# Attention blocks: earlier transpose and pickup of the next key block, query pickup ahead of the gate, and the last weight tile of each slab split at the tail of the preceding block

A Trainium2 kernel in raw Bass, reviewed for correctness before it was run.

## The reference

~~~python
import numpy as np
import jax, jax.numpy as jnp
from jax import lax
D_MODEL = 1024
BATCH = 1
SEQ = 1024
DEPTH = 1
N_META = 16
CHUNK = 128
PAD = CHUNK - N_META
RET_HEADS = 4
RET_QK_DIM = 128
RET_V_DIM = 256
SWA_Q_HEADS = 16
SWA_KV_HEADS = 4
SWA_GROUP = SWA_Q_HEADS // SWA_KV_HEADS
SWA_HEAD_DIM = 64
SWA_WINDOW = 128
D_FF = 4 * D_MODEL
EPS = 1e-6
RET_QK_W = RET_HEADS * RET_QK_DIM
RET_V_W = RET_HEADS * RET_V_DIM
SWA_Q_W = SWA_Q_HEADS * SWA_HEAD_DIM
SWA_KV_W = SWA_KV_HEADS * SWA_HEAD_DIM
IN_SPLITS = (RET_QK_W, RET_QK_W, RET_V_W, RET_V_W, SWA_Q_W, SWA_KV_W, SWA_KV_W, D_MODEL, D_MODEL)
D_IN = 2 * RET_QK_W + 2 * RET_V_W + SWA_Q_W + 2 * SWA_KV_W + 2 * D_MODEL
kernel_name = 'hybrid_retention_swa_block'
def rms_norm(x, g):
    xf = x.astype(jnp.float32)
    y = xf * lax.rsqrt(jnp.mean(xf * xf, axis=-1, keepdims=True) + EPS)
    return (y * g.astype(jnp.float32)).astype(x.dtype)
def retention(q, k, v):
    B, Lp = q.shape[0], q.shape[1]
    nb = Lp // CHUNK
    log_gamma = jnp.log1p(-(2.0 ** (-5.0 - jnp.arange(RET_HEADS, dtype=jnp.float32))))
    idx = jnp.arange(CHUNK, dtype=jnp.float32)
    diff = idx[:, None] - idx[None, :]
    intra = jnp.where(diff >= 0, jnp.exp(log_gamma[:, None, None] * jnp.maximum(diff, 0.0)), 0.0)
    q_decay = jnp.exp(log_gamma[:, None] * (idx + 1.0))[:, :, None]
    k_decay = jnp.exp(log_gamma[:, None] * (CHUNK - 1.0 - idx))[:, :, None]
    chunk_decay = jnp.exp(log_gamma * CHUNK)[:, None, None]
    k = k * (RET_QK_DIM ** -0.5)
    to_chunks = lambda t: t.reshape(B, nb, CHUNK, RET_HEADS, t.shape[-1]).transpose(1, 0, 3, 2, 4)
    qc, kc, vc = to_chunks(q), to_chunks(k), to_chunks(v)
    def step(state, inp):
        qn, kn, vn = inp
        s = jnp.einsum('bhqd,bhkd->bhqk', qn, kn) * intra
        o = (jnp.einsum('bhqk,bhkv->bhqv', s, vn)
             + jnp.einsum('bhqd,bhdv->bhqv', qn * q_decay, state))
        state = chunk_decay * state + jnp.einsum('bhkd,bhkv->bhdv', kn * k_decay, vn)
        return state, o
    state0 = jnp.zeros((B, RET_HEADS, RET_QK_DIM, RET_V_DIM), jnp.float32)
    _, o = lax.scan(step, state0, (qc, kc, vc))
    return o.transpose(1, 0, 3, 2, 4).reshape(B, Lp, RET_HEADS, RET_V_DIM).astype(q.dtype)
def sliding_window_attention(q, k, v, q_norm_g, k_norm_g, sinks):
    B, Lp = q.shape[0], q.shape[1]
    nb = Lp // CHUNK
    q = rms_norm(q, q_norm_g) * (SWA_HEAD_DIM ** -0.5)
    k = rms_norm(k, k_norm_g)
    qb = jnp.moveaxis(q.reshape(B, nb, CHUNK, SWA_KV_HEADS, SWA_GROUP, SWA_HEAD_DIM), 1, 0)
    kb = k.reshape(B, nb, CHUNK, SWA_KV_HEADS, SWA_HEAD_DIM)
    vb = v.reshape(B, nb, CHUNK, SWA_KV_HEADS, SWA_HEAD_DIM)
    shift = lambda t: jnp.pad(t, ((0, 0), (1, 0), (0, 0), (0, 0), (0, 0)))[:, :-1]
    k_band = jnp.moveaxis(jnp.concatenate([shift(kb), kb], axis=2), 1, 0)
    v_band = jnp.moveaxis(jnp.concatenate([shift(vb), vb], axis=2), 1, 0)
    k_meta = k[:, PAD:CHUNK]
    v_meta = v[:, PAD:CHUNK]
    slopes = (2.0 ** (-8.0 * jnp.arange(1, SWA_Q_HEADS + 1, dtype=jnp.float32) / SWA_Q_HEADS)
              ).reshape(SWA_KV_HEADS, SWA_GROUP)[:, :, None, None]
    sink = sinks.astype(jnp.float32).reshape(SWA_KV_HEADS, SWA_GROUP)[:, :, None, None]
    is_meta = jnp.arange(N_META + 2 * CHUNK) < N_META
    def block(args):
        qn, kn, vn, n = args
        t = n * CHUNK + jnp.arange(CHUNK)
        s = jnp.concatenate([PAD + jnp.arange(N_META), (n - 1) * CHUNK + jnp.arange(2 * CHUNK)])
        dist = t[:, None] - s[None, :]
        valid = (dist >= 0) & (is_meta[None, :] | ((dist < SWA_WINDOW) & (s[None, :] >= CHUNK)))
        keys = jnp.concatenate([k_meta, kn], axis=1)
        vals = jnp.concatenate([v_meta, vn], axis=1)
        scores = (jnp.einsum('bqhgd,bkhd->bhgqk', qn, keys).astype(jnp.float32)
                  - slopes * dist.astype(jnp.float32))
        scores = jnp.where(valid, scores, -jnp.inf)
        m = jnp.maximum(jnp.max(scores, axis=-1, keepdims=True), sink)
        p = jnp.exp(scores - m)
        probs = p / (jnp.sum(p, axis=-1, keepdims=True) + jnp.exp(sink - m))
        return jnp.einsum('bhgqk,bkhd->bqhgd', probs.astype(vals.dtype), vals)
    out = lax.map(block, (qb, k_band, v_band, jnp.arange(nb, dtype=jnp.int32)))
    return jnp.moveaxis(out, 0, 1).reshape(B, Lp, SWA_Q_W)
def mixer_layer(h, mix_norm_g, w_in, ret_norm_g, q_norm_g, k_norm_g, sinks, w_ret_branch, w_swa_branch, w_out):
    B, L = h.shape[0], h.shape[1]
    Lp = L + PAD
    hn = rms_norm(h, mix_norm_g)
    proj = hn @ w_in
    split_points = np.cumsum(IN_SPLITS)[:-1].tolist()
    rq, rk, rv, rg, sq, sk, sv, gr, gs = jnp.split(proj, split_points, axis=-1)
    pad = lambda t, nh: jnp.pad(t, ((0, 0), (PAD, 0), (0, 0))).reshape(B, Lp, nh, -1)
    y_ret = retention(pad(rq, RET_HEADS), pad(rk, RET_HEADS), pad(rv, RET_HEADS))[:, PAD:]
    y_ret = rms_norm(y_ret, ret_norm_g).reshape(B, L, RET_V_W) * jax.nn.silu(rg)
    y_swa = sliding_window_attention(pad(sq, SWA_Q_HEADS), pad(sk, SWA_KV_HEADS), pad(sv, SWA_KV_HEADS),
                                     q_norm_g, k_norm_g, sinks)[:, PAD:]
    merged = (jax.nn.sigmoid(gr) * (y_ret @ w_ret_branch)
              + jax.nn.sigmoid(gs) * (y_swa @ w_swa_branch))
    return merged @ w_out
def setup_inputs(seed: int = 0) -> dict:
    key = jax.random.key(seed)
    ks = jax.random.split(key, 16)
    f = jnp.float32
    nrm = lambda k, shape, scale: jax.random.normal(k, shape, f) * scale
    return {
        'x': nrm(ks[0], (BATCH, SEQ, D_MODEL), 1.0),
        'meta_tokens': nrm(ks[1], (N_META, D_MODEL), 1.0),
        'mix_norm_g': 1.0 + nrm(ks[2], (DEPTH, D_MODEL), 0.02),
        'w_in': nrm(ks[3], (DEPTH, D_MODEL, D_IN), D_MODEL ** -0.5),
        'ret_norm_g': 1.0 + nrm(ks[4], (DEPTH, RET_HEADS, RET_V_DIM), 0.02),
        'q_norm_g': 1.0 + nrm(ks[5], (DEPTH, SWA_HEAD_DIM), 0.02),
        'k_norm_g': 1.0 + nrm(ks[6], (DEPTH, SWA_HEAD_DIM), 0.02),
        'sinks': nrm(ks[7], (DEPTH, SWA_Q_HEADS), 0.5),
        'w_ret_branch': nrm(ks[8], (DEPTH, RET_V_W, D_MODEL), RET_V_W ** -0.5),
        'w_swa_branch': nrm(ks[9], (DEPTH, SWA_Q_W, D_MODEL), SWA_Q_W ** -0.5),
        'w_out': nrm(ks[10], (DEPTH, D_MODEL, D_MODEL), D_MODEL ** -0.5),
        'mlp_norm_g': 1.0 + nrm(ks[11], (DEPTH, D_MODEL), 0.02),
        'w_up': nrm(ks[12], (DEPTH, D_MODEL, D_FF), D_MODEL ** -0.5),
        'w_down': nrm(ks[13], (DEPTH, D_FF, D_MODEL), D_FF ** -0.5),
    }
def reference(x, meta_tokens, mix_norm_g, w_in, ret_norm_g, q_norm_g, k_norm_g, sinks,
              w_ret_branch, w_swa_branch, w_out, mlp_norm_g, w_up, w_down):
    B = x.shape[0]
    meta = jnp.broadcast_to(meta_tokens[None].astype(x.dtype), (B, N_META, D_MODEL))
    h = jnp.concatenate([meta, x], axis=1)
    for layer in range(DEPTH):
        h = h + mixer_layer(h, mix_norm_g[layer], w_in[layer], ret_norm_g[layer], q_norm_g[layer],
                            k_norm_g[layer], sinks[layer], w_ret_branch[layer], w_swa_branch[layer],
                            w_out[layer])
        hn = rms_norm(h, mlp_norm_g[layer])
        h = h + jnp.square(jax.nn.relu(hn @ w_up[layer])) @ w_down[layer]
    return h[:, N_META:]
_drawn_inputs = setup_inputs
def setup_inputs(seed=0):
    import zlib
    import numpy as np
    out = dict(_drawn_inputs(seed))
    spreads = {}
    factors = {'mix_norm_g': 3.69,
     'ret_norm_g': 8.0,
     'q_norm_g': 8.0,
     'k_norm_g': 8.0,
     'sinks': 8.0,
     'mlp_norm_g': 3.228}
    for name, (base, spread) in spreads.items():
        noise = np.random.default_rng([zlib.crc32(name.encode()), seed]).standard_normal(out[name].shape)
        drawn = base * np.exp(spread * noise) if base else spread * noise
        out[name] = __import__('jax').numpy.asarray(drawn.astype(out[name].dtype))
    for name, factor in factors.items():
        out[name] = (out[name] * factor).astype(out[name].dtype)
    return out
~~~

## The kernel before

This version passed the check below.

Parts that the change does not touch are left out, as marked.

~~~python
from contextlib import ExitStack
import numpy as np
import concourse.bass as bass
import concourse.mybir as mybir
F32 = mybir.dt.float32
F32R = mybir.dt.float32r
ALU = mybir.AluOpType
ACT = mybir.ActivationFunctionType
AX_X = mybir.AxisListType.X
P = 128
D = 1024
KT = D // P
T = 1024
NB = T // P
META = 16
SL = 512
HR, RV = 4, 256
HS, HD = 16, 64
NKEY = META + 2 * P
WKEY = NKEY + META
KEYS_OF = [slice(META, WKEY), slice(0, NKEY)]
EPS = 1e-6
FF_GROUPS = 4
COL_GR, COL_GS, COL_RG, COL_SQ, COL_KV = 4608, 5632, 2048, 3072, 4096
SLAB_B, SLAB_C, SLAB_D, SLAB_E, SLAB_F, SLAB_H = 4, 6, 9, 13, 17, 19
ACT_B, ACT_C, ACT_D, ACT_H = 32, 48, 72, 104
DVE_F, DVE_H = 32, 48
START = 1
KS_D = [[0, 1, 2], [3, 4, 5], [6, 7]]
SLOPES = [float(2.0 ** (-8.0 * (h + 1) / HS)) for h in range(HS)]
GAMMA = [1.0 - 2.0 ** (-5.0 - h) for h in range(HR)]
# ... lines 32 to 56 left out
def build(nc, x, meta, g_mix, w_in, g_ret, g_q, g_k, sinks, w_ret, w_swa, w_out, g_mlp, w_up, w_down,
          c_ident, c_mask, c_cols, c_dist, out):
    with ExitStack() as ctx:
        base = (nc.sbuf_base + 63) // 64 * 64
        O_R0, O_R1 = 0, 32768
        O_Q = 2 * KT * (T + META) * 4
        O_V = O_Q + 32768
        O_M = O_V + 32768
        O_WH = O_M + 32768
        O_WL = O_WH + KT * SL * 4
        O_RAW = O_WL + KT * SL * 4
        O_ST = O_RAW + 4 * SL * 4
        O_TB = O_ST + D * 4
        O_ID = O_TB + 2 * SL * 4
        O_SM = O_ID + P * 4
        O_X = O_SM + 1088
        def at(name, off, shape, dt=F32):
            return nc.alloc_sbuf_tensor_at(name, [P, *shape], dt, offset=base + off)
        HN = at("HN", 0, [2, KT, META + T], F32R)
        RT = at("RT", O_Q, [4, NB, SL])
        YS = [at("YS0", O_R0, [2, KT, SL], F32R), at("YS1", O_R1, [2, KT, SL], F32R)]
        YR = [at("YR0", O_Q, [2, KT, SL], F32R), at("YR1", O_R0, [2, KT, SL], F32R)]
        HN2 = [at("HN20", O_Q, [2, KT, SL], F32R), at("HN21", O_R0, [2, KT, SL], F32R)]
        H1 = at("H1", O_R1, [NB, D])
        MR = at("MR", O_M, [KT, T])
        MG = [at("MGH", O_M, [KT, T], F32R), at("MGL", O_V, [KT, T], F32R)]
        U = [at("UH", O_M, [KT, T], F32R), at("UL", O_V, [KT, T], F32R)]
        WH = at("WH", O_WH, [KT, SL], F32R)
        WL = at("WL", O_WL, [KT, SL], F32R)
        RAW = at("RAW", O_RAW, [4, SL])
        ST = at("ST", O_ST, [D])
        TB = at("TB", O_TB, [2, SL])
        IDN = at("IDN", O_ID, [P])
        SS = at("SS", O_SM, [16])
        STD = at("STD", O_SM + 64, [16])
        RSTD = at("RSTD", O_SM + 128, [16])
# ... lines 93 to 95 left out
        COLS = at("COLS", O_SM + 288, [4, HR])
        SSR = at("SSR", O_SM + 352, [NB, HR])
        SCR = at("SCR", O_SM + 480, [NB, HR])
        EPSC = at("EPSC", O_SM + 608, [1])
        SK = at("SK", O_SM + 672, [HS])
        NSK = at("NSK", O_SM + 736, [HS])
        SSM = at("SSM", O_SM + 800, [8])
        GBC = at("GBC", O_M, [D])
        XR = at("XR", O_M + 4096, [4, D])
        MRK = at("MRK", O_M + 24576, [3, SL])
        JUNK = at("JUNK", O_X, [D])
        QS = at("QS", O_M, [SL])
        KD = at("KD", O_M + 2048, [SL])
        QTR = at("QTR", O_M + 4096, [SL])
        KTR = at("KTR", O_M + 6144, [SL])
        SMK = at("SMK", O_M + 8192, [SL])
        STA = at("STA", O_M + 10240, [HR * RV])
        KDM = at("KDM", O_M + 14336, [SL])
        MASK = at("MASK", O_X + 4096, [SL])
        KV = at("KV", O_M, [NB + 1, SL])
        MKV = at("MKV", O_M + 18432, [SL])
        KST = at("KST", O_M + 21504, [2, 4, P], F32R)
        GQ = at("GQ", O_M + 30720, [HD])
        GK = at("GK", O_M + 30976, [HD])
        GQK = at("GQK", O_M + 25600, [HD])
        KNF = at("KNF", O_M + 25856, [256])
        PTS = at("PTS", O_M + 27776, [2, 4, P])
        RSW = at("RSW", O_M + 31872, [NB, 20])
        PR = at("PR", O_X, [2, 2 * NKEY])
        PTM = at("PTM", O_X + 4352, [2, P])
        DT = at("DT", O_X + 6144, [2, WKEY])
        MX = at("MX", O_X + 8576, [2, HS])
        NM = at("NM", O_X + 8704, [2, HS])
        SE = at("SE", O_X + 8832, [2, HS])
        RS = at("RS", O_X + 8960, [2, HS])
        ES = at("ES", O_X + 9088, [2, HS])
        QNF = at("QNF", O_V, [D])
        QST = at("QST", O_V + 4096, [HS, 2, HD], F32R)
        QT = at("QT", O_V + 12288, [HS, P], F32R)
        KTS = [at("KTH", O_V + 20480, [4, WKEY], F32R), at("KTL", O_V + 25088, [4, WKEY], F32R)]
        IDR = at("IDR", O_V + 29696, [P], F32R)
        MVB = at("MVB", O_V + 30720, [4, 2, HD])
        YB = at("YB", O_V, [2, D])
        GB = at("GB", O_V + 8192, [2, KT, P])
        GBR = at("GBR", O_V + 16384, [D])
        TH = at("TH", O_X, [4, SL])
        GBM = at("GBM", O_X, [D])
        TU = at("TU", O_X + 4096, [2, SL])
        JUNK2 = at("JUNK2", O_X + 4096, [D])
        B = [ctx.enter_context(nc.psum_tensor(f"bank{i}", [P, SL], F32)) for i in range(8)]
        y_raw = nc.dram_tensor("y_raw", [NB, P, 2, SL], F32, kind="Internal").ap()
        gates = nc.dram_tensor("gates", [6, 2, 4, P, SL], F32, kind="Internal").ap()
        def sem(name):
            return ctx.enter_context(nc.semaphore(name))
# ... lines 150 to 189 left out
        def _(sp):
            def load_slab(slab, source, first=False):
                for k in range(KT):
                    if not (first and k < 4):
                        sp.wait_ge(w_ready, 8 * slab + k - 3)
                    sp.dma_start(RAW[:, k % 4, :], source(k)).then_inc(raw_full[k % 4], 16)
# ... lines 196 to 207 left out
            with sp.Fori(0, 2) as c:
                load_slab(SLAB_D + c, w_cols(w_in, COL_GS + c * SL))
            with sp.Fori(0, 2) as c:
                load_slab(SLAB_D + 2 + c, w_cols(w_in, COL_RG + c * SL))
            for i, w in enumerate((w_swa, w_ret, w_out)):
                with sp.Fori(0, 2) as c:
                    load_slab(SLAB_E + 2 * i + c, w_cols(w, c * SL))
            with sp.Fori(0, FF_GROUPS) as g:
                for c in range(2):
# ... lines 217 to 227 left out
        def _(pool):
# ... lines 229 to 263 left out
            for hl in range(2):
                pool.dma_start(MVB[hl * META:(hl + 1) * META, :, hl, :],
                               MKV[0:META, 256:512].rearrange("p (g d) -> p g d", g=4)).then_inc(mvb_done, 16)
            with pool.Fori(0, 4) as pr:
                for s in range(2):
                    pool.wait_ge(sc_rdy, HS * (2 * pr + s) + START)
                    pool.dma_start(DT[:, 1 - s, :], c_dist[2 * pr + s + 1]).then_inc(dt_full[1 - s], 16)
                    for q in range(4):
                        store_gate(ACT_D + 8 * pr + 4 * s + q, 2 + pr, 4 * s + q)
            pool.wait_ge(gst_done[0], 16 * (24 + START))
            pool.wait_ge(gst_done[1], 16 * (24 + START))
# ... lines 275 to 317 left out
        def _(pe):
            for one in (qt_full, kt_full, s_full, o_full, sc_full, pv_full):
                pe.sem_inc(one, START)
            def three(bank, ahi, alo, bhi, blo, first, last, frees):
                mm = pe.matmul(bank, ahi, bhi, start=first, stop=False)
                if frees:
                    mm.then_inc(w_free, 1)
                pe.matmul(bank, alo, bhi, start=False, stop=False)
                return pe.matmul(bank, ahi, blo, start=False, stop=last)
            def step(form, bank, k, f, act, slab, opening, closing):
                if opening:
                    pe.wait_ge(w_ready, 8 * slab + k + 1)
                frees = opening and k == 0 and not (isinstance(slab, int) and slab == 0)
                hi, lo = act(k)
                if form == "S":
# ... lines 333 to 471 left out
            def attention_block(pr, s, last):
                n = 2 * pr + s
                def weave(t):
                    q = t // 3
                    j = ACT_D + 8 * pr + 4 * s + q
                    if t % 3 == 0:
                        pe.wait_ge(a_free, j - 1)
                    for k in KS_D[t % 3]:
                        mm = step("S", B[q % 2], k, q, hn_half(s), SLAB_D + pr, s == 0 and q == 0,
                                  s == 1 and q == 3)
                    if t % 3 == 2:
                        mm.then_inc(a_full, 1)
                for t in range(12):
# ... lines 485 to 507 left out
                            if hh == 0:
                                pe.wait_ge(akT_rdy, 2 * n + 4)
                            if hh >= 2:
                                pe.wait_ge(sc_rdy, HS * n + hh - 1 + START)
                            pe.matmul(B[2 + hh % 2][:, 0:NKEY], QT[:, hh, :], KTS[0][:, g, KEYS_OF[hh % 2]], start=True,
                                      stop=False)
                            pe.matmul(B[2 + hh % 2][:, 0:NKEY], QT[:, hh, :], KTS[1][:, g, KEYS_OF[hh % 2]], start=False,
                                      stop=True).then_inc(sc_full, 1)
                    if t >= 4:
                        p = t - 4
                        g = p // 2
                        vs = slice(256 + g * HD, 256 + (g + 1) * HD)
                        if p == 0:
                            pe.wait_ge(mvb_done, 32)
                        pe.wait_ge(ptv_rdy, 8 * n + p + 1 + START)
                        pe.wait_ge(ptm_rdy, 8 * n + p + 1 + START)
                        pe.wait_ge(y_rdy, 8 * n + p + START)
                        pe.matmul(B[7][:, 0:P], PTM[0:2 * META, p % 2, :],
                                  MVB[0:2 * META, g, :, :].rearrange("p a d -> p (a d)"), start=True, stop=False)
                        for hl in range(2):
                            for sl in range(2):
                                blk = n + 1 if sl == s else n
                                mm = pe.matmul(B[7][:, hl * HD:(hl + 1) * HD], PTS[:, p % 2, 2 * hl + sl, :],
                                               KV[:, blk, vs], start=False, stop=hl == 1 and sl == 1)
                        mm.then_inc(pv_full, 1)
                    if t == 10 and not last:
                        transpose_new_k(n + 1)
                    if t == 11 and not last:
                        transpose_q(n + 1)
            with pe.Fori(0, 3) as pr:
                for s in range(2):
                    attention_block(pr, s, False)
            for s in range(2):
                attention_block(3, s, s == 1)
            def transpose_yr(b):
                pe.wait_ge(ysc_rdy, b + 1)
                if b >= 1:
                    pe.wait_ge(yt_rdy, 2 * b)
                for k in range(KT):
                    mm = pe.transpose(B[2 + k // 4][:, (k % 4) * P:(k % 4 + 1) * P], ST[:, k * P:(k + 1) * P],
                                      IDN[:, :])
                    if k % 4 == 3:
                        mm.then_inc(yt_full, 1)
            def transpose_ys(b, u, bank):
                for k in range(4):
                    mm = pe.transpose(bank[:, k * P:(k + 1) * P], RT[:, u, b, k * P:(k + 1) * P], IDN[:, :])
                mm.then_inc(st_full, 1)
            pe.wait_ge(y_rdy, 8 * NB + START)
            for u in range(2):
                for b in range(4):
                    if u == 1:
                        pe.wait_ge(ysl_rdy, b + 1)
                    transpose_ys(b, u, B[2 + b])
            for j in range(32):
                branch, c, half, f = j // 16, (j // 8) % 2, (j // 4) % 2, j % 4
                slab = SLAB_E + 2 * branch + c
                if j >= 2:
                    pe.wait_ge(d_free, j - 1)
# ... lines 566 to 629 left out
        def _(act):
            for one in (meta_free, ptv_rdy):
                act.sem_inc(one, START)
            def split_hi(slab, k, first=False):
                act.wait_ge(raw_full[k % 4], 16 * (2 * slab + k // 4 + 1))
                if not first:
                    act.wait_ge(w_free, 8 * slab + k - 7)
                act.copy(WH[:, k, :], RAW[:, k % 4, :]).then_inc(w_hi, 1)
            def next_hi(slab, tiles=KT - 1):
                for k in range(tiles):
                    split_hi(slab, k)
            def square_x(b):
                rows = P if b < NB else META
# ... lines 643 to 663 left out
            for k in range(4):
                split_hi(0, k, first=True)
            hi_x(0)
            square_x(1)
            for k in range(4, KT):
                split_hi(0, k, first=True)
            for b in range(NB):
                hi_x(b + 1)
# ... lines 672 to 677 left out
            with act.Fori(1, 4) as c:
                split_hi(c, KT - 1)
                act.wait_ge(meta_full, c)
                act.copy(MRK[0:META, c - 1, :], B[6][0:META, :]).then_inc(meta_free, 1)
# ... lines 682 to 690 left out
            with act.Fori(0, 2) as it:
                for r in range(4):
# ... lines 693 to 695 left out
                    if r == 0:
                        split_hi(SLAB_B + it, KT - 1)
                    act.wait_ge(qt_full, n + 1 + START)
                    act.wait_ge(o_full, n + START)
                    act.copy(QTR[:, :], B[2][:, :]).then_inc(qT_rdy, 1)
                    tanh_gate(ACT_B + 8 * it + 2 * r, 2 * r, 4 * it + r).then_inc(a_free, 1)
                    if r == 3:
                        for k in range(4):
                            split_hi(SLAB_B + it + 1, k)
                    act.wait_ge(oraw_rdy, n + 1 + START)
                    for h in range(HR):
# ... lines 707 to 710 left out
                    if r == 3:
                        for k in range(4, KT - 1):
                            split_hi(SLAB_B + it + 1, k)
                    tanh_gate(ACT_B + 8 * it + 2 * r + 1, 2 * r + 1, 4 * it + r).then_inc(a_free, 1)
            split_hi(SLAB_C, KT - 1)
            act.wait_ge(st_rdy, NB + 1)
            act.wait_ge(meta_full, 4)
# ... lines 718 to 736 left out
            def hi_qk(n):
                act.wait_ge(qf_rdy, n + 2)
                act.wait_ge(ak_full, 2 * (n + 1))
                if not (isinstance(n, int) and n == 0):
                    act.wait_ge(aq_full, 4 * n)
                act.copy(QST[:, :, 0, :], QNF[:, :].rearrange("p (h d) -> p h d", h=HS))
                hi_k(P).then_inc(qh_rdy, 1)
            def take_q(n):
                act.wait_ge(sc_full, HS * n + START)
                for u in range(4):
                    act.wait_ge(aq_full, 4 * n + u + 1)
                    act.copy(QT[:, 4 * u:4 * u + 4, :],
                             B[2 + u][:, :].rearrange("p (k t) -> p k t", k=4)).then_inc(aqT_rdy, 1)
            for c in range(2):
                split_hi(SLAB_C + 1 + c, KT - 1)
                for b in range(NB):
                    if c == 1 and b == 5:
                        hi_qk(0)
                    if b == NB - 1:
                        next_hi(SLAB_C + 2 + c)
                    if c == 1 and b == NB - 1:
                        take_q(0)
                    act.wait_ge(a_full, ACT_C + 8 + 8 * c + b + 1)
                    act.copy(RT[:, c, b, :], B[b % 2][:, :])
                    act.wait_ge(c_red, 8 * c + b + 8)
                    act.activation(ST[:, (b % 2) * SL:(b % 2 + 1) * SL], B[b % 2][:, :], ACT.Square)\
                       .then_inc(a_free, 1)
                    if c == 0 and b == 2:
                        act.wait_ge(scr_step, 1)
                        act.activation(SCR[:, :, :], SCR[:, :, :], ACT.Sqrt, bias=EPSC[:, 0:1]).then_inc(c_std, 1)
                    if c == 1 and b == 2:
                        root(19, RSW[:, 0:2, :])
                        root(1, SSM[0:META, 0:4])
                    if c == 1 and b == 3:
                        act.wait_ge(qf_rdy, 1)
                        hi_k(META).then_inc(qh_rdy, 1)
            root(25, RSW[:, 2:NB, :])
            def attention_block(pr, s, kind, last):
                n = 2 * pr + s
                for t in range(12):
                    if t == 0 and s == 0:
                        split_hi(SLAB_D + pr, KT - 1)
                    if 3 <= t <= 10:
                        p = t - 3
                        act.wait_ge(pt_full, 8 * n + p + 1)
                        act.wait_ge(pv_full, 8 * n + max(p - 1, 0) + START)
                        act.copy(PTS[:, p % 2, :, :],
                                 B[4 + p % 2][:, :].rearrange("p (k t) -> p k t", k=4)).then_inc(ptv_rdy, 1)
                    if 2 <= t <= 9:
                        p = t - 2
                        act.wait_ge(nm_rdy, 8 * n + p + 1)
                        act.wait_ge(se_rdy, 8 * n + p + 1)
                        act.activation(ES[:, s, 2 * p:2 * p + 2], SE[:, s, 2 * p:2 * p + 2], ACT.Exp)
                        for hl in range(2):
                            hh = 2 * p + hl
                            e = act.activation(PR[:, p % 2, hl * NKEY:(hl + 1) * NKEY],
                                               PR[:, p % 2, hl * NKEY:(hl + 1) * NKEY], ACT.Exp,
                                               bias=NM[:, s, hh:hh + 1], accum_out=RS[:, s, hh:hh + 1])
                        e.then_inc(e_rdy, 1)
                    if t == 7 and not last:
                        hi_qk(n + 1)
                    if s == 1 and t >= 9:
                        for k in KS_D[t - 9]:
                            if k < KT - 1:
                                split_hi(SLAB_D + pr + 1, k)
                    if t % 3 == 2:
                        q = t // 3
                        g = tanh_gate(ACT_D + 8 * pr + 4 * s + q, 4 * s + q, 8 + 4 * pr + 2 * s + q // 2)
                        g.then_inc(a_free if kind == 0 else th_rdy, 1)
                    if t == 11 and not last:
                        take_q(n + 1)
            with act.Fori(0, 2) as pr:
                for s in range(2):
                    attention_block(pr, s, 0, False)
            for pr in (2, 3):
                for s in range(2):
                    attention_block(pr, s, 1, pr == 3 and s == 1)
            def hi_yr(b):
                for u in range(2):
                    act.wait_ge(yt_rdy, 2 * b + u + 1)
                    act.copy(YR[b // 4][:, 0, 4 * u:4 * u + 4, (b % 4) * P:(b % 4 + 1) * P],
                             TB[:, u, :].rearrange("p (k t) -> p k t", k=4)).then_inc(yh_rdy, 1)
            def hi_ys(i, b, u, bank):
                act.wait_ge(st_full, i + 1)
                act.copy(YS[b // 4][:, 0, 4 * u:4 * u + 4, (b % 4) * P:(b % 4 + 1) * P],
                         bank[:, :].rearrange("p (k t) -> p k t", k=4)).then_inc(sh_rdy, 1)
            for u in range(2):
                for b in range(4):
                    hi_ys(4 * u + b, b, u, B[2 + b])
            for j in range(32):
                if j == 0:
                    split_hi(SLAB_E, KT - 1)
                if j < 4:
                    for u in range(2):
                        hi_ys(8 + 2 * j + u, 4 + j, u, B[4 + u])
                if j % 8 == 7:
                    next_hi(SLAB_E + j // 8 + 1, KT)
                if 4 <= j < 8:
                    hi_yr(j - 4)
                elif 12 <= j < 16:
                    act.wait_ge(d_full, 12)
                    hi_yr(j - 8)
                if j >= 16:
                    i = j - 16
                    f, half = 4 * (i // 8) + i % 4, (i // 4) % 2
                    act.wait_ge(e2_sum, i + 1)
                    act.copy(MG[0][:, f, half * SL:(half + 1) * SL], TB[:, 1, :]).then_inc(e2_hi, 1)
            def hi_h(b):
                for u in range(2):
                    act.wait_ge(xt_full, 2 * (NB + 1) + 2 * b + u + 1)
                    act.copy(HN2[b // 4][:, 0, 4 * u:4 * u + 4, (b % 4) * P:(b % 4 + 1) * P],
                             B[2 + u][:, :].rearrange("p (k t) -> p k t", k=4)).then_inc(hn_hi, 1)
            def square_h(b):
                act.wait_ge(d_free, DVE_F + 8 + b + 1)
                act.activation(JUNK2[:, :], H1[:, b, :], ACT.Square, accum_out=SS2[:, b:b + 1]).then_inc(ss_rdy, 1)
                act.wait_ge(ss_rdy, NB + 1 + b + 1)
                act.activation(STD2[:, b:b + 1], SS2[:, b:b + 1], ACT.Sqrt, scale=1.0 / D,
                               bias=EPSC[:, 0:1]).then_inc(std_rdy, 1)
            next_hi(SLAB_F + 1, KT)
            for b in range(NB):
# ... lines 857 to 860 left out
                square_h(b)
            def mlp(g, last):
                for c in range(2):
                    for gi in range(8):
# ... lines 865 to 875 left out
                for c in range(2):
                    if not (last and c == 1):
                        next_hi(SLAB_H + 4 * g + 3 + c, KT)
            mlp(0, False)
# ... lines 880 to 883 left out
        def _(dve):
            for one in (sm_rdy, kT_rdy, oraw_rdy, ptm_rdy, y_rdy, sc_rdy, u_rdy):
                dve.sem_inc(one, START)
            def split_lo(slab, k):
                dve.wait_ge(w_hi, 8 * slab + k + 1)
                dve.tensor_tensor(WL[:, k, :], RAW[:, k % 4, :], WH[:, k, :].bitcast(F32), ALU.subtract)\
                   .then_inc(w_ready, 1)
            def next_lo(slab, tiles=KT - 1):
                for k in range(tiles):
                    split_lo(slab, k)
            dve.memset(EPSC[:, :], EPS).then_inc(eps_set, 1)
            def norm_x(b):
# ... lines 896 to 917 left out
            for k in range(4):
                split_lo(0, k)
            lo_x(0)
            for k in range(4, KT):
                split_lo(0, k)
            norm_x(1)
            for b in range(NB):
# ... lines 925 to 928 left out
            def heads(ap, n=HR):
                return ap.rearrange("p (h d) -> p h d", h=n)
            split_lo(1, KT - 1)
            dve.wait_ge(meta_free, 1 + START)
            dve.wait_ge(gst_done[0], 16)
# ... lines 934 to 938 left out
            with dve.Fori(2, 4) as c:
                split_lo(c, KT - 1)
                next_lo(c + 1)
            dve.wait_ge(c_full, 16 * 3)
# ... lines 943 to 945 left out
            with dve.Fori(0, 2) as it:
                for r in range(4):
# ... lines 948 to 953 left out
                    if r == 0:
                        split_lo(SLAB_B + it, KT - 1)
                    dve.wait_ge(kt_full, n + 1 + START)
                    dve.wait_ge(s_full, n + START)
# ... lines 958 to 961 left out
                    if r == 3:
                        for k in range(4):
                            split_lo(SLAB_B + it + 1, k)
                    dve.wait_ge(o_full, n + 1 + START)
                    dve.wait_ge(u_full, n + 2)
# ... lines 967 to 975 left out
                    if r == 3:
                        for k in range(4, KT - 1):
                            split_lo(SLAB_B + it + 1, k)
            def reduce_c(outap, inap):
                dve.tensor_reduce(outap, inap, AX_X, ALU.add).then_inc(c_red, 1)
            split_lo(SLAB_C, KT - 1)
            dve.memset(KV[:, 0, :], 0.0).then_inc(kv_zero, 1)
            dve.wait_ge(yraw_done, 16 * NB)
# ... lines 984 to 1034 left out
            for c in range(2):
                split_lo(SLAB_C + 1 + c, KT - 1)
                for b in range(NB):
                    if c == 1 and b == 5:
# ... lines 1039 to 1041 left out
                    if b == NB - 1:
                        next_lo(SLAB_C + 2 + c)
                    dve.wait_ge(a_free, ACT_C + 8 + 8 * c + b + 1)
                    reduce_c(RSW[:, b, 8 * c:8 * c + 8],
                             heads(ST[:, (b % 2) * SL:(b % 2 + 1) * SL], 8))
                    if c == 0 and b == 1:
                        dve.tensor_tensor(SCR[:, :, :], SSR[:, :, :],
                                          COLS[:, 2, :].unsqueeze(1).to_broadcast([P, NB, HR]),
                                          ALU.mult).then_inc(scr_step, 1)
                    if c == 0 and b == 3:
                        root_inverse(1, SCR[:, :, :], SCR[:, :, :])
                        dve.tensor_tensor(SCR[:, :, :], SCR[:, :, :],
                                          COLS[:, 3, :].unsqueeze(1).to_broadcast([P, NB, HR]),
                                          ALU.mult).then_inc(scr_step, 1)
                    if c == 1 and b == 2:
                        root_inverse(2, RSW[:, 0:2, :], RSW[:, 0:2, :])
                        root_inverse(3, SSM[0:META, 4:8], SSM[0:META, 0:4])
                        dve.wait_ge(d_set, 1)
                        normed_k(1, META, MKV[0:META, 0:256], SSM[0:META, 4:8]).then_inc(qf_rdy, 1)
                    if c == 1 and b == 3:
                        dve.wait_ge(qh_rdy, 1)
                        lo_k(META).then_inc(ql_rdy, 1)
                        normed_qk(0)
                    if c == 1 and b == 4:
                        take_k(1, META, 0, NKEY)
            root_inverse(4, RSW[:, 2:NB, :], RSW[:, 2:NB, :])
            def attention_block(pr, s, kind, last):
                n = 2 * pr + s
                for t in range(12):
                    if t == 11 and not last:
                        take_new_k(n + 1, 1 - s)
                    if t == 0:
                        if s == 0:
                            split_lo(SLAB_D + pr, KT - 1)
                        dve.wait_ge(dt_full[s], 16 * (pr + 1))
                    if 3 <= t <= 10:
                        p = t - 3
                        dve.wait_ge(ptm_full, 8 * n + p + 1)
                        if p >= 2:
                            dve.wait_ge(pv_full, 8 * n + p - 1 + START)
                        dve.tensor_copy(PTM[0:2 * META, p % 2, :], B[6][0:2 * META, 0:P]).then_inc(ptm_rdy, 1)
                    if 1 <= t <= 8:
                        p = t - 1
                        if p >= 2:
                            dve.wait_ge(ptm_full, 8 * n + p - 1)
                        for hl in range(2):
                            hh = 2 * p + hl
                            dve.wait_ge(sc_full, HS * n + hh + 1 + START)
                            dve.scalar_tensor_tensor(out=PR[:, p % 2, hl * NKEY:(hl + 1) * NKEY],
                                                     in0=DT[:, s, KEYS_OF[hl]],
                                                     scalar=SLOPES[hh], in1=B[2 + hh % 2][:, 0:NKEY],
                                                     op0=ALU.mult, op1=ALU.add).then_inc(sc_rdy, 1)
                        dve.wait_ge(sc_rdy, HS * n + 2 * p + 2 + START)
                        dve.tensor_reduce(MX[:, s, 2 * p:2 * p + 2], heads(PR[:, p % 2, :], 2), AX_X, ALU.max)\
                           .then_inc(mx_rdy, 1)
                        dve.wait_ge(mx_rdy, 8 * n + p + 1)
                        cs = slice(2 * p, 2 * p + 2)
                        dve.scalar_tensor_tensor(out=NM[:, s, cs], in0=MX[:, s, cs], scalar=-1.0,
                                                 in1=NSK[:, cs], op0=ALU.mult, op1=ALU.min).then_inc(nm_rdy, 1)
                        dve.wait_ge(nm_rdy, 8 * n + p + 1)
                        dve.tensor_tensor(SE[:, s, cs], SK[:, cs], NM[:, s, cs], ALU.add).then_inc(se_rdy, 1)
                    if t >= 4:
                        p = t - 4
                        cs = slice(2 * p, 2 * p + 2)
                        dve.wait_ge(e_rdy, 8 * n + p + 1)
                        dve.tensor_tensor(RS[:, s, cs], RS[:, s, cs], ES[:, s, cs], ALU.add).then_inc(den_rdy, 1)
                        dve.wait_ge(den_rdy, 16 * n + 2 * p + 1)
                        dve.reciprocal(ES[:, s, cs], RS[:, s, cs]).then_inc(den_rdy, 1)
                        dve.wait_ge(den_rdy, 16 * n + 2 * p + 2)
                        dve.wait_ge(pv_full, 8 * n + p + 1 + START)
                        dve.tensor_tensor(RT[:, p // 4, n, (p % 4) * P:(p % 4 + 1) * P]
                                          .rearrange("p (h d) -> p h d", h=2),
                                          B[7][:, 0:P].rearrange("p (h d) -> p h d", h=2),
                                          ES[:, s, cs].unsqueeze(2).to_broadcast([P, 2, HD]), ALU.mult)\
                           .then_inc(y_rdy, 1)
                    if t == 6 and not last:
                        normed_qk(n + 1)
                    if t == 8 and not last:
                        lo_qk(n + 1)
                    if s == 1 and t >= 9:
                        for k in KS_D[t - 9]:
                            if k < KT - 1:
                                split_lo(SLAB_D + pr + 1, k)
                    if t % 3 == 2 and kind == 1:
                        q = t // 3
                        dve.wait_ge(th_rdy, 8 * (pr - 2) + 4 * s + q + 1)
                        dve.scalar_tensor_tensor(out=TB[:, q % 2, :], in0=TB[:, q % 2, :], scalar=1.0,
                                                 in1=B[q % 2][:, :], op0=ALU.add, op1=ALU.mult)\
                           .then_inc(a_free, 1)
            with dve.Fori(0, 2) as pr:
                for s in range(2):
                    attention_block(pr, s, 0, False)
            for pr in (2, 3):
                for s in range(2):
                    attention_block(pr, s, 1, pr == 3 and s == 1)
            def scale_yr(b):
                dve.wait_ge(yb_full[b % 2], 16 * (b // 2 + 1))
                if b == 0:
                    dve.wait_ge(gm_full, 16)
                    dve.wait_ge(scr_step, 2)
                if b >= 1:
                    dve.wait_ge(yt_full, 2 * b)
                for h in range(HR):
                    y = dve.scalar_tensor_tensor(out=ST[:, h * RV:(h + 1) * RV],
                                                 in0=YB[:, b % 2, h * RV:(h + 1) * RV],
                                                 scalar=SCR[:, b, h:h + 1], in1=GBR[:, h * RV:(h + 1) * RV],
                                                 op0=ALU.mult, op1=ALU.mult)
                y.then_inc(ysc_rdy, 1)
            def gate_yr(b):
                for u in range(2):
                    dve.wait_ge(yt_full, 2 * b + u + 1)
                    if u == 0:
                        dve.wait_ge(gb_full[b % 2], 32 * (b // 2 + 1))
                        if b == 0:
                            dve.wait_ge(gst_done[0], 16 * (24 + START))
                            dve.wait_ge(gst_done[1], 16 * (24 + START))
                    dve.tensor_tensor(TB[:, u, :].rearrange("p (k t) -> p k t", k=4),
                                      B[2 + u][:, :].rearrange("p (k t) -> p k t", k=4),
                                      GB[:, b % 2, 4 * u:4 * u + 4, :], ALU.mult).then_inc(yt_rdy, 1)
                for u in range(2):
                    cols = slice((b % 4) * P, (b % 4 + 1) * P)
                    dve.wait_ge(yh_rdy, 2 * b + u + 1)
                    dve.tensor_tensor(YR[b // 4][:, 1, 4 * u:4 * u + 4, cols],
                                      TB[:, u, :].rearrange("p (k t) -> p k t", k=4),
                                      YR[b // 4][:, 0, 4 * u:4 * u + 4, cols].bitcast(F32), ALU.subtract)\
                       .then_inc(yl_rdy, 1)
            def lo_ys(i, b, u, bank):
                cols = slice((b % 4) * P, (b % 4 + 1) * P)
                dve.wait_ge(sh_rdy, i + 1)
                dve.tensor_tensor(YS[b // 4][:, 1, 4 * u:4 * u + 4, cols],
                                  bank[:, :].rearrange("p (k t) -> p k t", k=4),
                                  YS[b // 4][:, 0, 4 * u:4 * u + 4, cols].bitcast(F32), ALU.subtract)\
                   .then_inc(ysl_rdy, 1)
            for u in range(2):
                for b in range(4):
                    lo_ys(4 * u + b, b, u, B[2 + b])
            for j in range(32):
                if j == 0:
                    split_lo(SLAB_E, KT - 1)
                if j < 4:
                    for u in range(2):
                        lo_ys(8 + 2 * j + u, 4 + j, u, B[4 + u])
                if j % 8 == 7:
                    next_lo(SLAB_E + j // 8 + 1, KT)
                if 4 <= j < 7:
                    gate_yr(j - 4)
                elif 12 <= j < 15:
                    gate_yr(j - 8)
                i = j % 16
                f, half = 4 * (i // 8) + i % 4, (i // 4) % 2
                hs = slice(half * SL, (half + 1) * SL)
                dve.wait_ge(d_full, j + 1)
                dve.wait_ge(tg_full[j % 4], 16 * (j // 4 + 1))
                if j < 16:
                    dve.scalar_tensor_tensor(out=MR[:, f, hs], in0=TH[:, j % 4, :], scalar=1.0, in1=B[6 + j % 2][:, :],
                                             op0=ALU.add, op1=ALU.mult).then_inc(d_free, 1)
                    if j in (7, 15):
                        gate_yr(3 + 4 * (j // 8))
                    if 3 <= j < 7:
                        scale_yr(j - 3)
                    if 11 <= j < 15:
                        scale_yr(j - 7)
                else:
                    if j == 16:
# ... lines 1206 to 1231 left out
            for c in range(2):
                for b in range(NB):
# ... lines 1234 to 1244 left out
                    if c == 1:
                        norm_h(b)
            def mlp(g, last):
                for c in range(2):
                    for gi in range(8):
# ... lines 1250 to 1261 left out
                for c in range(2):
                    for b in range(NB):
                        if b == NB - 1 and not (last and c == 1):
                            next_lo(SLAB_H + 4 * g + 3 + c, KT)
                        dve.wait_ge(d_full, DVE_H + 16 * g + 8 * c + b + 1)
# ... lines 1267 to 1272 left out
_INS = ["x", "meta_tokens", "mix_norm_g", "w_in", "ret_norm_g", "q_norm_g", "k_norm_g", "sinks",
        "w_ret_branch", "w_swa_branch", "w_out", "mlp_norm_g", "w_up", "w_down"]
def kernel(**inputs):
# ... lines 1276 to 1286 left out
    for name, a in arrays.items():
        args.append(nc.dram_tensor(name, a.shape, mybir.dt.from_np(a.dtype), kind="ExternalInput").ap())
    args.append(nc.dram_tensor("h_out", (T, D), F32, kind="ExternalOutput").ap())
# ... lines 1290 to 1293 left out
~~~

## The change

The change shortens the seams between attention blocks. The next block's keys are transposed one step earlier (t == 9) and taken by the Vector engine at t == 10, and the Scalar engine takes the next queries before its last gate, so the next block's scores can start sooner. The eighth tile of each weight slab is now split at the end of the block that precedes its use. This gives one rule from slab D through the first slab of the branch phase and removes the special cases at t == 0 and j == 0.

~~~diff
--- before.py
+++ after.py
@@ -529,9 +529,9 @@
                                 blk = n + 1 if sl == s else n
                                 mm = pe.matmul(B[7][:, hl * HD:(hl + 1) * HD], PTS[:, p % 2, 2 * hl + sl, :],
                                                KV[:, blk, vs], start=False, stop=hl == 1 and sl == 1)
                         mm.then_inc(pv_full, 1)
-                    if t == 10 and not last:
+                    if t == 9 and not last:
                         transpose_new_k(n + 1)
                     if t == 11 and not last:
                         transpose_q(n + 1)
             with pe.Fori(0, 3) as pr:
@@ -769,14 +769,13 @@
                         root(1, SSM[0:META, 0:4])
                     if c == 1 and b == 3:
                         act.wait_ge(qf_rdy, 1)
                         hi_k(META).then_inc(qh_rdy, 1)
+            split_hi(SLAB_D, KT - 1)
             root(25, RSW[:, 2:NB, :])
             def attention_block(pr, s, kind, last):
                 n = 2 * pr + s
                 for t in range(12):
-                    if t == 0 and s == 0:
-                        split_hi(SLAB_D + pr, KT - 1)
                     if 3 <= t <= 10:
                         p = t - 3
                         act.wait_ge(pt_full, 8 * n + p + 1)
                         act.wait_ge(pv_full, 8 * n + max(p - 1, 0) + START)
@@ -798,14 +797,16 @@
                     if s == 1 and t >= 9:
                         for k in KS_D[t - 9]:
                             if k < KT - 1:
                                 split_hi(SLAB_D + pr + 1, k)
+                    if t == 11 and not last:
+                        take_q(n + 1)
                     if t % 3 == 2:
                         q = t // 3
                         g = tanh_gate(ACT_D + 8 * pr + 4 * s + q, 4 * s + q, 8 + 4 * pr + 2 * s + q // 2)
                         g.then_inc(a_free if kind == 0 else th_rdy, 1)
-                    if t == 11 and not last:
-                        take_q(n + 1)
+                    if t == 11 and s == 1:
+                        split_hi(SLAB_D + pr + 1, KT - 1)
             with act.Fori(0, 2) as pr:
                 for s in range(2):
                     attention_block(pr, s, 0, False)
             for pr in (2, 3):
@@ -823,10 +824,8 @@
             for u in range(2):
                 for b in range(4):
                     hi_ys(4 * u + b, b, u, B[2 + b])
             for j in range(32):
-                if j == 0:
-                    split_hi(SLAB_E, KT - 1)
                 if j < 4:
                     for u in range(2):
                         hi_ys(8 + 2 * j + u, 4 + j, u, B[4 + u])
                 if j % 8 == 7:
@@ -1063,17 +1062,16 @@
                         lo_k(META).then_inc(ql_rdy, 1)
                         normed_qk(0)
                     if c == 1 and b == 4:
                         take_k(1, META, 0, NKEY)
+            split_lo(SLAB_D, KT - 1)
             root_inverse(4, RSW[:, 2:NB, :], RSW[:, 2:NB, :])
             def attention_block(pr, s, kind, last):
                 n = 2 * pr + s
                 for t in range(12):
-                    if t == 11 and not last:
+                    if t == 10 and not last:
                         take_new_k(n + 1, 1 - s)
                     if t == 0:
-                        if s == 0:
-                            split_lo(SLAB_D + pr, KT - 1)
                         dve.wait_ge(dt_full[s], 16 * (pr + 1))
                     if 3 <= t <= 10:
                         p = t - 3
                         dve.wait_ge(ptm_full, 8 * n + p + 1)
@@ -1127,8 +1125,10 @@
                         dve.wait_ge(th_rdy, 8 * (pr - 2) + 4 * s + q + 1)
                         dve.scalar_tensor_tensor(out=TB[:, q % 2, :], in0=TB[:, q % 2, :], scalar=1.0,
                                                  in1=B[q % 2][:, :], op0=ALU.add, op1=ALU.mult)\
                            .then_inc(a_free, 1)
+                    if t == 11 and s == 1:
+                        split_lo(SLAB_D + pr + 1, KT - 1)
             with dve.Fori(0, 2) as pr:
                 for s in range(2):
                     attention_block(pr, s, 0, False)
             for pr in (2, 3):
@@ -1175,10 +1175,8 @@
             for u in range(2):
                 for b in range(4):
                     lo_ys(4 * u + b, b, u, B[2 + b])
             for j in range(32):
-                if j == 0:
-                    split_lo(SLAB_E, KT - 1)
                 if j < 4:
                     for u in range(2):
                         lo_ys(8 + 2 * j + u, 4 + j, u, B[4 + u])
                 if j % 8 == 7:
~~~

## The check

The check is the build for the chip, then a run in the instruction-level simulator with its race detector on. The run must end, and the outputs must be finite and agree with the reference within bounds. The ways it can end:

A. it passes
B. a data race: two accesses to the same memory (SBUF, PSUM or DRAM) that nothing orders, a PSUM bank conflict among them
C. a semaphore race: a wait that different increments can meet, or an increment or clear that is not ordered with a wait and can change what the wait sees
D. deadlock or hang: instructions wait on each other for ever, whether the build finds the cycle, the simulator stops, or the run times out
E. NaN or inf turns up in an output or on the way
F. wrong values: finite, but they differ from the reference by more than the check allows
G. a read of memory that was never written or still holds another tile's data, or an access out of bounds
H. the build refuses the kernel: no space, an operand or instruction that the hardware rules do not allow, or a check of the builder such as low-precision accumulation
I. the chip stops the program with an error

## The review, before the run

**Keys at t == 9 / t == 10.** PE's PV step at t = 9 (p = 5) waits `y_rdy >= 8n + 5 + START`, which the Vector engine raises at t = 8. By then it has passed `dve.wait_ge(sc_rdy, HS * n + 2 * p + 2 + START)` for p = 7, so the score banks B[2] and B[3] have been read. `lo_qk(n + 1)` is issued by the Vector engine at t = 8 and needs `hi_qk(n + 1)` from ACT at t = 7. Neither needs PE beyond t = 8. The bodies of `transpose_new_k` and `take_new_k` are not shown. Banks 2 and 3 are the only two whole banks free at that point and through t = 10.

**KTS overwritten at t = 10.** At t = 8 the Vector engine has waited `sc_full` for all 16 heads, so no score matmul of block n still reads the old columns. Safe.

**take_q before tanh_gate.** `take_q(n + 1)` waits for all scores and for PE's transposes at t = 11. Those need PV p = 7, hence `ptv_rdy` from ACT at t = 10, and `ptm_rdy` and `y_rdy` from the Vector engine at t = 10. PE does not need gate q = 3 until t = 3 of the next block (`a_free >= j - 1`). No cycle.

**w_free counts.** `split_hi(slab, 7)` waits `w_free >= 8 * slab`. The visible part of `step` sets `frees = opening and k == 0 and not (slab == 0)`, and `three` then increments `w_free` on that first matmul. The previous slab's tile 7 is therefore released by the opening of the next slab. The closing pass must supply the other seven. Eight there would make nine per slab, and the waits would no longer protect WH. The guard `if k < KT - 1` at t >= 9 and the old placement of tile 7 agree with this.

**Slab D start and the seams between pr values.** ACT and the Vector engine block on tile 7 until PE issues `weave(0)` of the next block. PE gets there: `a_free` needs only gate q = 2 of the old block, `w_ready` for tile 0 came from t = 9, and `take_q` and `take_new_k` are already done. For these seams the new place is nearly the same program point as the old t == 0. Moving the first split ahead of `root(25, ...)` is also harmless, since PE's opening of slab D does not need the root.

**The last block, pr = 3, s = 1 (least trust).** The new line is guarded only by `t == 11 and s == 1`, so it runs here with slab SLAB_D + 4 = 13 = SLAB_E.
- ACT waits for `w_free >= 104`. After slabs 0 to 12 have closed, the count is 13 × 7 closing plus 12 opening increments, which is 103. The 104th is PE's first matmul of slab 13, at j = 0.
- Before j = 0, PE runs `transpose_ys` for u = 0, then for u = 1 executes `pe.wait_ge(ysl_rdy, b + 1)`.
- `ysl_rdy` comes only from `lo_ys` on the Vector engine, which waits `sh_rdy` from `hi_ys` on ACT.
- In ACT's program `hi_ys` now follows the blocked `split_hi(13, 7)`. On the Vector engine `lo_ys` follows `split_lo(13, 7)`, which waits `w_hi >= 112` from that same split.

So ACT waits for PE, PE waits for the Vector engine at `ysl_rdy >= 1`, and the Vector engine waits for ACT. None of `w_free`, `ysl_rdy` or `sh_rdy` has another visible producer or a START credit. The old code split this tile at `j == 0`, after the eight `hi_ys` and `lo_ys` calls, so PE could pass the u = 1 transposes and open the slab.

**Other points.** Numerics, shapes and layouts are unchanged. RAW for tile 7 of slab 13 loads once `w_ready` reaches 108, which the Vector engine supplies with tile 3 at t = 10. The missing `w_free` increment is thus the only thing that blocks the split.

Chances: A 4%, B 3%, C 1%, D 90%, E 0.5%, F 0.5%, G 0.5%, H 0.5%, I 0%.

Forecast: D

## The result

The version deadlocked.

~~~text
DeadlockException: Deadlock detected!
simulate(): machine quiescent with 60 timeline(s) still parked — deadlock:
  core 0 I-12670: parked on SemWait { wait: SyncWait { sync_type: semaphore, id: 104, ant_name: Some("w_hi"), wait_mode: sem_ge_imm, wait_value: Some(112), wait_reg: None }, receive_overhead_ns: 7 }
  core 0 I-12672: parked on DeviceAcquire { device: Engine { engine: DVE, component: WAIT_STAGE }, role: OTHER, parts: DeviceParts { mask: 65535, mode: 0 } }
  core 0 I-12674: parked on DeviceAcquire { device: Engine { engine: DVE, component: WAIT_STAGE }, role: OTHER, parts: DeviceParts { mask: 65535, mode: 0 } }
  core 0 I-12676: parked on DeviceAcquire { device: Engine { engine: DVE, component: WAIT_STAGE }, role: OTHER, parts: DeviceParts { mask: 65535, mode: 0 } }
  core 0 I-12678: parked on DeviceAcquire { device: Engine { engine: DVE, component: WAIT_STAGE }, role: OTHER, parts: DeviceParts { mask: 65535, mode: 0 } }
  core 0 I-12680: parked on DeviceAcquire { device: Engine { engine: DVE, component: WAIT_STAGE }, role: OTHER, parts: DeviceParts { mask: 65535, mode: 0 } }
  core 0 I-12682: parked on DeviceAcquire { device: Engine { engine: DVE, component: WAIT_STAGE }, role: OTHER, parts: DeviceParts { mask: 65535, mode: 0 } }
  core 0 I-12684: parked on DeviceAcquire { device: Engine { engine: DVE, component: WAIT_STAGE }, role: OTHER, parts: DeviceParts { mask: 65535, mode: 0 } }
  core 0 I-12686: parked on DeviceAcquire { device: Engine { engine: DVE, component: WAIT_STAGE }, role: OTHER, parts: DeviceParts { mask: 65535, mode: 0 } }
  core 0 I-1353: parked on SemWait { wait: SyncWait { sync_type: semaphore, id: 110, ant_name: Some("d_free"), wait_mode: sem_ge_imm, wait_value: Some(1), wait_reg: None }, receive_overhead_ns: 8 }
  core 0 I-13911: parked on SemWait { wait: SyncWait { sync_type: semaphore, id: 105, ant_name: Some("w_ready"), wait_mode: sem_ge_reg, wait_value: None, wait_reg: Some("SP_tmp_535") }, receive_overhead_ns: 0 }
  core 0 I-4732: parked on DeviceAcquire { device: Engine { engine: PE, component: WAIT_STAGE }, role: OTHER, parts: DeviceParts { mask: 65535, mode: 0 } }
  core 0 I-4732: parked on SemWait { wait: SyncWait { sync_type: semaphore, id: 190, ant_name: Some("ysl_rdy"), wait_mode: sem_ge_imm, wait_value: Some(1), wait_reg: None }, receive_overhead_ns: 29 }
  core 0 I-4733: parked on DeviceAcquire { device: Engine { engine: PE, component: WAIT_STAGE }, role: OTHER, parts: DeviceParts { mask: 65535, mode: 0 } }
  core 0 I-4734: parked on De
~~~

## The repair

A later version passed the same check. Against the failing version:

~~~diff
--- before.py
+++ after.py
@@ -798,19 +798,19 @@
                         for k in KS_D[t - 9]:
                             if k < KT - 1:
                                 split_hi(SLAB_D + pr + 1, k)
                     if t == 11 and not last:
                         take_q(n + 1)
                     if t % 3 == 2:
                         q = t // 3
                         g = tanh_gate(ACT_D + 8 * pr + 4 * s + q, 4 * s + q, 8 + 4 * pr + 2 * s + q // 2)
                         g.then_inc(a_free if kind == 0 else th_rdy, 1)
-                    if t == 11 and s == 1:
+                    if t == 11 and s == 1 and not last:
                         split_hi(SLAB_D + pr + 1, KT - 1)
             with act.Fori(0, 2) as pr:
                 for s in range(2):
                     attention_block(pr, s, 0, False)
             for pr in (2, 3):
                 for s in range(2):
                     attention_block(pr, s, 1, pr == 3 and s == 1)
             def hi_yr(b):
                 for u in range(2):
@@ -819,18 +819,20 @@
                              TB[:, u, :].rearrange("p (k t) -> p k t", k=4)).then_inc(yh_rdy, 1)
             def hi_ys(i, b, u, bank):
                 act.wait_ge(st_full, i + 1)
                 act.copy(YS[b // 4][:, 0, 4 * u:4 * u + 4, (b % 4) * P:(b % 4 + 1) * P],
                          bank[:, :].rearrange("p (k t) -> p k t", k=4)).then_inc(sh_rdy, 1)
             for u in range(2):
                 for b in range(4):
                     hi_ys(4 * u + b, b, u, B[2 + b])
             for j in range(32):
+                if j == 0:
+                    split_hi(SLAB_E, KT - 1)
                 if j < 4:
                     for u in range(2):
                         hi_ys(8 + 2 * j + u, 4 + j, u, B[4 + u])
                 if j % 8 == 7:
                     next_hi(SLAB_E + j // 8 + 1, KT)
                 if 4 <= j < 8:
                     hi_yr(j - 4)
                 elif 12 <= j < 16:
                     act.wait_ge(d_full, 12)
@@ -1120,19 +1122,19 @@
                         for k in KS_D[t - 9]:
                             if k < KT - 1:
                                 split_lo(SLAB_D + pr + 1, k)
                     if t % 3 == 2 and kind == 1:
                         q = t // 3
                         dve.wait_ge(th_rdy, 8 * (pr - 2) + 4 * s + q + 1)
                         dve.scalar_tensor_tensor(out=TB[:, q % 2, :], in0=TB[:, q % 2, :], scalar=1.0,
                                                  in1=B[q % 2][:, :], op0=ALU.add, op1=ALU.mult)\
                            .then_inc(a_free, 1)
-                    if t == 11 and s == 1:
+                    if t == 11 and s == 1 and not last:
                         split_lo(SLAB_D + pr + 1, KT - 1)
             with dve.Fori(0, 2) as pr:
                 for s in range(2):
                     attention_block(pr, s, 0, False)
             for pr in (2, 3):
                 for s in range(2):
                     attention_block(pr, s, 1, pr == 3 and s == 1)
             def scale_yr(b):
                 dve.wait_ge(yb_full[b % 2], 16 * (b // 2 + 1))
@@ -1170,18 +1172,20 @@
                 dve.wait_ge(sh_rdy, i + 1)
                 dve.tensor_tensor(YS[b // 4][:, 1, 4 * u:4 * u + 4, cols],
                                   bank[:, :].rearrange("p (k t) -> p k t", k=4),
                                   YS[b // 4][:, 0, 4 * u:4 * u + 4, cols].bitcast(F32), ALU.subtract)\
                    .then_inc(ysl_rdy, 1)
             for u in range(2):
                 for b in range(4):
                     lo_ys(4 * u + b, b, u, B[2 + b])
             for j in range(32):
+                if j == 0:
+                    split_lo(SLAB_E, KT - 1)
                 if j < 4:
                     for u in range(2):
                         lo_ys(8 + 2 * j + u, 4 + j, u, B[4 + u])
                 if j % 8 == 7:
                     next_lo(SLAB_E + j // 8 + 1, KT)
                 if 4 <= j < 7:
                     gate_yr(j - 4)
                 elif 12 <= j < 15:
                     gate_yr(j - 8)
~~~

## Which parts matter

Each of these was run through the same check:

- only the part of the repair at lines 807 to 807 (from `if t == 11 and s == 1:`) of the failing version: deadlocked, as before
- only the part of the repair at lines 828 to 828 (from `if j < 4:`) of the failing version: deadlocked, as before
- only the part of the repair at lines 1129 to 1129 (from `if t == 11 and s == 1:`) of the failing version: deadlocked, as before
- only the part of the repair at lines 1179 to 1179 (from `if j < 4:`) of the failing version: deadlocked, as before
- the repair without its part at lines 807 to 807 (from `if t == 11 and s == 1:`) of the failing version: deadlocked, as before
- the repair without its part at lines 828 to 828 (from `if j < 4:`) of the failing version: deadlocked, as before

## Why

The fault is the guard on the two new lines at the end of the attention block, `if t == 11 and s == 1:`, one on ACT and one on the Vector engine. In the last block, pr = 3 and s = 1, `SLAB_D + pr + 1` is 9 + 3 + 1 = 13, which is `SLAB_E`. The change also deleted the later splits at `if j == 0:`, so tile 7 of slab 13 is now split before the branch phase begins.

Code order on each engine after that block:

- **ACT:** `split_hi(13, 7)`, then the eight `hi_ys` calls, then the j loop.
- **Vector engine:** `split_lo(13, 7)`, then the eight `lo_ys` calls, then the j loop.
- **PE:** `transpose_ys` for u = 0, then for u = 1 `pe.wait_ge(ysl_rdy, b + 1)` before each `transpose_ys` call, then the j loop, which opens slab 13.

The waits close a ring.

- `split_hi(13, 7)` waits for `w_free` at 8 · 13 + 7 − 7 = 104. By the visible `frees` rule, the opening matmul of slab 13 supplies the last of these, and it stands after PE's u = 1 transposes. The closing increments are in lines left out, so the count of 103 at that point is inferred.
- PE waits for `ysl_rdy >= 1`, at u = 1, b = 0. In the printed code only `lo_ys` raises it.
- The first `lo_ys` stands after `split_lo(13, 7)`, which waits for `w_hi` at 8 · 13 + 7 + 1 = 112. Only ACT's blocked split brings that count. `lo_ys` would also need `sh_rdy` from `hi_ys`, which stands behind the same split on ACT.

The message shows two of the three edges: `w_hi` with wait_value 112, with Vector instructions queued behind it, and PE on `ysl_rdy` with wait_value 1. The text breaks off before any entry that names ACT, so the `w_free` edge rests on the code. The SP wait on `w_ready` fits a count that stops at 111. The `d_free` wait at 1 fits a Vector engine that never reaches j = 0. Both read as consequences.

The repair adds `and not last` to both guards and puts both splits back at `j == 0`, after the `hi_ys` and `lo_ys` loops. PE can then finish its transposes and open slab 13, which releases tile 7. This removes the ring; it does not merely hide it from the check.

The runs of parts show that no single part is enough.

- With either ACT part missing, the kernel still deadlocks. Without the guard at line 807, ACT still blocks before `hi_ys`. Without the split at line 828, nothing on ACT splits tile 7 of slab 13.
- The repair without one of the Vector parts is not run. By reading, both are needed. Without line 1129 the Vector engine still waits for `w_hi` 112 ahead of `lo_ys`. Without line 1179 the last `w_ready` of slab 13 is missing at j = 0.

The repair keeps the transpose at t == 9, `take_new_k` at t == 10, `take_q` ahead of the gate, the splits moved ahead of `root(25, ...)` and `root_inverse(4, ...)`, and the tail splits for pr = 0 to 2. That version passes, so none of these caused the failure.

The evidence does not settle which engine holds the `d_free` wait, nor where each engine stopped in the runs of parts, whose messages are not printed.

## On a chip

The kernel would hang on a chip too, because the ring is made of semaphore waits written in the code and no engine can pass its own. The Trainium skill's page "Debugging Trainium Hangs" lists an unsatisfiable set of semaphore waits as a cause of kernel hangs, which end in an execution timeout; no chip run is shown.

## The review in hindsight

The review found the fault and chose the right letter. The deciding step was to put a number into the loosely guarded line: "so it runs here with slab SLAB_D + 4 = 13 = SLAB_E". It then placed the `w_free` wait, the `ysl_rdy` wait and the `w_hi` wait in each engine's code order. The message confirms `w_hi` at 112 and PE at `ysl_rdy` 1, and the printed part has no entry that names ACT.

It also told the harmless seams from the harmful one. Between pr values nothing that PE needs before the opening of the next slab stands behind the tail split, while after the last block PE has transposes that depend on the Vector engine. The passing repair bears this out, since it keeps the tail split everywhere but in the last block.

One step was weaker than it sounds. "Banks 2 and 3 are the only two whole banks free at that point" does not show which banks `transpose_new_k` uses, as its body is left out. The repaired version passes with that move, so nothing turned on it.

## What to carry to other kernels

When a blocking wait moves to the tail of a loop body, check the last trip apart from the others, because what follows it on the other engines may differ. Find the instruction that satisfies the moved wait, then list everything its engine must pass first and ask whether any of that comes from code now behind the wait. When a split is done by two engines, check the place of both halves: in the runs above, no single part of the repair freed the kernel.
